# A change to a kernel

A Trainium2 kernel in Tile. Each change is traced through the code before it is run; then its result is given, and at the end why.

## The inputs

From the reference program:

~~~python
D_MODEL = 1024
BATCH = 1
SEQ = 512
DEPTH = 2
N_MIXERS = 2
N_HGRN_LAYERS = (DEPTH + 1) // 2
N_ATTN_LAYERS = DEPTH // 2
HGRN_EXPAND = 128
HGRN_HEADS = D_MODEL // HGRN_EXPAND
HGRN_HEAD_K = HGRN_EXPAND
HGRN_HEAD_V = D_MODEL // HGRN_HEADS
HGRN_CHUNK = 32
ATTN_HEAD_DIM = 64
ATTN_HEADS = D_MODEL // (2 * ATTN_HEAD_DIM)
ATTN_BLOCK = 128
ROPE_THETA = 10000.0
MOE_GROUPS = 4
MOE_EXPERTS_PER_GROUP = 8
MOE_EXPERTS = MOE_GROUPS * MOE_EXPERTS_PER_GROUP
MOE_TOP_K = 2
MOE_FF = D_MODEL // 2
MOE_BLOCK = 256
DEEPNORM_ALPHA = (2 * DEPTH) ** 0.25
DEEPNORM_BETA = (8 * DEPTH) ** -0.25
NORM_EPS = 1e-5
kernel_name = "hybrid_hgrn2_diffattn_hmoe_deepnorm"
_drawn_inputs = setup_inputs
def setup_inputs(seed: int = 0) -> dict:
    key = jax.random.key(seed)
    ks = jax.random.split(key, 24)
    D, F, E = D_MODEL, MOE_FF, MOE_EXPERTS
    nrm = lambda k, shape, s: jax.random.normal(k, shape, jnp.float32) * s
    hgrn_w_in = nrm(ks[6], (N_HGRN_LAYERS, D, 4 * D), D ** -0.5)
    hgrn_w_in = hgrn_w_in.at[:, :, 2 * D:3 * D].multiply(DEEPNORM_BETA)
    attn_w_in = nrm(ks[10], (N_ATTN_LAYERS, D, 3 * D), D ** -0.5)
    attn_w_in = attn_w_in.at[:, :, 2 * D:].multiply(DEEPNORM_BETA)
    return {
        "x": nrm(ks[0], (BATCH, SEQ, D), 1.0),
        "c": nrm(ks[1], (BATCH, D), 1.0),
        "ada_w": nrm(ks[2], (DEPTH, D, 6 * D), 0.5 * D ** -0.5),
        "ada_b": nrm(ks[3], (DEPTH, 6 * D), 0.02),
        "ln_g": 1.0 + nrm(ks[4], (DEPTH, 2, D), 0.02),
        "ln_b": nrm(ks[5], (DEPTH, 2, D), 0.02),
        "hgrn_w_in": hgrn_w_in,
        "hgrn_w_out": nrm(ks[7], (N_HGRN_LAYERS, D, D), DEEPNORM_BETA * D ** -0.5),
        "hgrn_lb": nrm(ks[8], (N_HGRN_LAYERS, HGRN_HEADS * HGRN_HEAD_K), 0.5),
        "hgrn_norm_w": 1.0 + nrm(ks[9], (N_HGRN_LAYERS, HGRN_HEAD_V), 0.02),
        "attn_w_in": attn_w_in,
        "attn_w_out": nrm(ks[11], (N_ATTN_LAYERS, D, D), DEEPNORM_BETA * D ** -0.5),
        "attn_lambda": nrm(ks[12], (N_ATTN_LAYERS, 4, ATTN_HEAD_DIM), 0.1),
        "attn_subln_w": 1.0 + nrm(ks[13], (N_ATTN_LAYERS, 2 * ATTN_HEAD_DIM), 0.02),
        "router_g_w": nrm(ks[14], (DEPTH, D, MOE_GROUPS), D ** -0.5),
        "router_g_b": nrm(ks[15], (DEPTH, MOE_GROUPS), 0.01),
        "router_e_w": nrm(ks[16], (DEPTH, D, E), D ** -0.5),
        "router_e_b": nrm(ks[17], (DEPTH, E), 0.01),
        "moe_w1": nrm(ks[18], (DEPTH, E, D, F), D ** -0.5),
        "moe_w3": nrm(ks[19], (DEPTH, E, D, F), D ** -0.5),
        "moe_w2": nrm(ks[20], (DEPTH, E, F, D), DEEPNORM_BETA * F ** -0.5),
    }
def setup_inputs(seed=0):
    import zlib
    import numpy as np
    out = dict(_drawn_inputs(seed))
    spreads = {}
    factors = {'ada_b': 4.767,
     'hgrn_norm_w': 146.846,
     'attn_lambda': 8.0,
     'attn_subln_w': 110.116,
     'router_g_b': 198.155,
     'router_e_b': 168.593}
    for name, (base, spread) in spreads.items():
        noise = np.random.default_rng([zlib.crc32(name.encode()), seed]).standard_normal(out[name].shape)
        drawn = base * np.exp(spread * noise) if base else spread * noise
        out[name] = __import__('jax').numpy.asarray(drawn.astype(out[name].dtype))
    for name, factor in factors.items():
        out[name] = (out[name] * factor).astype(out[name].dtype)
    return out
~~~

## The kernel

This version passes the check below. Parts that the changes do not touch are left out, as marked.

~~~python
import functools
import math
from contextlib import ExitStack
import concourse.bass as bass
import concourse.tile as tile
from concourse import mybir
from concourse._compat import with_exitstack
F32 = mybir.dt.float32
F32R = mybir.dt.float32r
BF16 = mybir.dt.bfloat16
I32 = mybir.dt.int32
U8 = mybir.dt.uint8
AF = mybir.ActivationFunctionType
OP = mybir.AluOpType
AX = mybir.AxisListType
PSUM = bass.MemoryType.PSUM
DRAM = bass.MemoryType.DRAM
D = 1024
S = 512
P = 128
NT = S // P
ND = D // P
FF = 512
NF = FF // P
NE = 32
NG = 4
NI = 39
NIP = 40
TINY = 16
BIG = 3.0e38
# ... lines 31 to 38 left out
def make_consts(K):
    nc, pool = K.nc, K.consts
    K.ones_f = pool.tile([P, P], F32, name="ones_f")
    nc.vector.memset(K.ones_f, 1.0)
    K.jp = pool.tile([P, P], I32, name="jp")
    nc.gpsimd.iota(K.jp, pattern=[[1, P]], base=0, channel_multiplier=-1)
    K.ident = pool.tile([P, P], F32, name="ident")
    nc.vector.tensor_scalar(K.ident, K.jp, 0.0, None, op0=OP.is_equal)
    K.before = pool.tile([P, P], BF16, name="before")
    nc.vector.tensor_scalar(K.before, K.jp, 0.0, None, op0=OP.is_gt)
    K.ones_b = pool.tile([P, P], BF16, name="ones_b")
    nc.vector.memset(K.ones_b, 1.0)
    K.iota_f = pool.tile([P, P], F32, name="iota_f")
    nc.gpsimd.iota(K.iota_f, pattern=[[1, P]], base=0, channel_multiplier=0,
                   allow_small_or_imprecise_dtypes=True)
    K.iota = pool.tile([P, 2], F32, name="iota_p")
    K.iota_p = K.iota[:, 0:1]
    nc.gpsimd.iota(K.iota_p, pattern=[[0, 1]], base=0, channel_multiplier=1,
                   allow_small_or_imprecise_dtypes=True)
    K.desc = pool.tile([P, NE], F32, name="desc")
    nc.gpsimd.iota(K.desc, pattern=[[-1, NE]], base=NE, channel_multiplier=0,
                   allow_small_or_imprecise_dtypes=True)
    K.tokm = pool.tile([P, 2, NT], F32, name="tokm")
    nc.gpsimd.iota(K.tokm, pattern=[[0, 2], [1, NT]], base=-8, channel_multiplier=0,
                   allow_small_or_imprecise_dtypes=True)
    K.spare = K.iota[:, 1:2]
    nc.vector.tensor_scalar(K.spare, K.iota_p, float(S), None, op0=OP.add)
def rsqrt(*args):
    drain(rsqrt_steps(*args))
def rsqrt_steps(K, pool, out, v, n, table=False):
# ... lines 69 to 74 left out
        nc.vector.tensor_scalar(out.bitcast(I32), v.bitcast(I32), 1, None, op0=OP.logical_shift_right)
        nc.vector.tensor_scalar(out.bitcast(I32), out.bitcast(I32), -1.0, float(0x5F3759DF),
                                op0=OP.mult, op1=OP.add)
    for _ in range(1 if table else 3):
# ... lines 79 to 89 left out
    for _ in range(n):
        K.nc.tensor.matmul(out, K.ident, K.ident, start=True, stop=True)
def weave(main, *others):
    due = [0.0] * len(others)
    for n, _ in enumerate(main):
# ... lines 95 to 100 left out
def drain(*gens):
    for g in gens:
        for _ in g:
            pass
def alternate(*gens):
    live = list(gens)
# ... lines 107 to 112 left out
def drain_of(g):
    drain(g)
# ... lines 115 to 119 left out
class Stream:
    def __init__(self, K, blocks, hi=None, lo=None):
        self.K, self.todo, self.ready = K, [(b, j) for b in blocks for j in range(4)], []
        self.hi, self.lo = hi, lo
        self.raws = []
    def fetch(self, n):
        while len(self.raws) < n and self.todo:
            blk, j = self.todo.pop(0)
            raw = self.K.stage.tile([P, 1024], F32, name="raw", bufs=12)
            self.K.nc.sync.dma_start(raw, blk[:, j * 1024:(j + 1) * 1024])
            self.raws.append((raw, j))
    def ahead(self, n):
        while len(self.ready) < n and (self.raws or self.todo):
            K, nc = self.K, self.K.nc
            self.fetch(1)
            raw, j = self.raws.pop(0)
            if self.hi is None:
                hi = K.wp.tile([P, 2, 512], F32R, name="w_hi", bufs=4)
                lo = K.wp.tile([P, 2, 512], F32R, name="w_lo", bufs=4)
            else:
                hi, lo = self.hi[:, 2 * j:2 * j + 2, :], self.lo[:, 2 * j:2 * j + 2, :]
            raw2 = raw.rearrange("p (k n) -> p k n", k=2)
            nc.scalar.activation(hi, raw2, AF.Copy)
            K.lo_eng.tensor_tensor(lo, raw2, hi.bitcast(F32), OP.subtract)
            self.ready.append((hi, lo))
    def take(self):
        self.ahead(3)
        return self.ready.pop(0)
def wout(K, l):
    K.wout = [Stream(K, [K.w_out[l][h]]) for h in range(2)]
# ... lines 150 to 153 left out
    w.hi, w.lo = (K.wp.tile([P, ND, 512], F32R, name=n) for n in ("hh", "hl"))
# ... lines 155 to 158 left out
def proj(K, st, psum, hh, hl, rows, done, late=False):
# ... lines 160 to 181 left out
def proj_rows(K, st, psum, hh, hl, done):
    nc = K.nc
    st.ahead(4)
    W = [st.ready.pop(0) for _ in range(4)]
# ... lines 186 to 202 left out
        w = K.stage.tile([P, 1024], F32, name="raw", bufs=12)
# ... lines 204 to 231 left out
        w = K.stage.tile([P, 1024], F32, name="raw", bufs=12)
# ... lines 233 to 269 left out
def hgrn(K, pool, psum, st, hh, hl, o):
# ... lines 271 to 284 left out
    def consts():
# ... lines 286 to 326 left out
    def scan(h):
# ... lines 328 to 330 left out
            return psum.tile([P, 4, P], F32, name="sc", bufs=2)
        sc = scores()
# ... lines 333 to 340 left out
        for i in range(9):
            m = 1 << i
            nb = S // (2 * m)
            sc = scores()
# ... lines 345 to 418 left out
    mod = ada(K, psum, "ada", [(0, i, h, float(i == 4), None) for i in (2, 4, 3, 5) for h in range(2)]
              + [(1, i, h, float(i), K.h1s[1] if i else K.h1b[1]) for i in (0, 1) for h in range(2)])
    b0 = block(False, q_done(0))
    K.start = consts
# ... lines 423 to 426 left out
    K.lo_eng = nc.gpsimd
# ... lines 428 to 430 left out
    K.lo_eng = nc.vector
    drain(s)
    K.wsteps = wout(K, 0)
    weave(chain(proj_rows(K, st, psum, hh, hl, g_done(1))), (finish(4, 4), 1.0), (mod, 1.0))
    drain(mod)
    next(K.wsteps)
    load_table(K, AF.Sqrt)
def attn_consts(K):
    nc, pool = K.nc, K.consts
    t = K.stage.tile([P, 1024], F32, name="raw", bufs=12)
    lp, pr = (t[:, i * 256:i * 256 + 256].rearrange("p (a b) -> p a b", a=4) for i in range(2))
# ... lines 442 to 460 left out
    K.attn = nlam, wn, cos, sin, ident_b, causal
def attention(K, pool, psum, st, hh, hl, o):
# ... lines 463 to 466 left out
    T, due = {}, []
    def qk_done(name, half):
        def f(t, ps):
            if t == 0:
                T[name, half] = pool.tile([P, 4, S], F32, name=name, bufs=2)
            dst = T[name, half]
            pv = ps.rearrange("p (m w d) -> p m w d", m=8, w=2)
            tt = K.stage.tile([P, 1024], F32, name="raw", bufs=12)
# ... lines 475 to 481 left out
            def turn():
                tr = psum.tile([P, 4, P], F32, name="tr")
                for h in range(4):
                    nc.tensor.transpose(tr[:, h, :], tf[:, h * P:(h + 1) * P], K.ident)
                nc.scalar.activation(dst[:, :, t * P:(t + 1) * P], tr, AF.Copy)
# ... lines 487 to 492 left out
    def heads(half, units, tags, after):
        qT, kT = T["qT", half], T["kT", half]
        U = {}
        def score(u):
# ... lines 497 to 499 left out
            sc = []
# ... lines 501 to 507 left out
        def probs(u):
            h, t, n, sc = U[u]
            z = pool.tile([P, 10], F32, name="st", bufs=4)
            mx, nm, l, c, cc = (z[:, 2 * j:2 * j + 2] for j in range(5))
            p = K.stage.tile([P, 1024], F32, name="raw", bufs=12).rearrange("p (m n) -> p m n", m=2)
# ... lines 513 to 519 left out
        def mix(u):
# ... lines 521 to 565 left out
        for _ in range(n):
# ... lines 567 to 570 left out
        for _ in steps:
# ... lines 572 to 577 left out
    mod = ada(K, psum, "po", [(1, i, h, float(i == 4), None) for i in (2, 4, 3, 5) for h in range(2)])
    K.scratch = Ctx()
    K.scratch.lng, K.scratch.lnb = (v[1].rearrange("p t n -> p (t n)")[:, j * D:(j + 1) * D] for j in range(2))
    yield proj_rows(K, st, psum, hh, hl, qk_done("qT", 0))
    weave(chain(block(qk_done("kT", 0)), block(v_done(0))), (mod, 0.6), (K.rows, 0.3))
    drain(K.rows)
    s0 = heads(0, [(h, t) for h in range(4) for t in range(NT)], lambda u: ["sc0", "sc1"], {15: finish(0, 0, 4)})
    K.lo_eng = nc.gpsimd
    weave(chain(block(qk_done("qT", 1)), block(qk_done("kT", 1))), (s0, 0.6), (mod, 0.7))
    drain(s0)
    drain(mod)
# ... lines 589 to 592 left out
    weave(turning(proj_rows(K, st, psum, hh, hl, v_done(1))), (s1, 0.9), (f, 1.0))
    weave(s1, (w, 0.8), (f, 1.0))
    load_table(K, AF.Sqrt)
    drain(f)
    K.wsteps = chain(w, finish(1, NT - 1, 1, True))
def row_bcast(K, pool, name, src, t=None):
    t = pool.tile([P, D], F32, name=name) if t is None else t
    K.nc.sync.dma_start(t, src.to_broadcast([P, D]))
    return t
def moments(K, pool, r, bufs=2):
    nc = K.nc
    bs = pool.tile([P, 2, 6], F32, name="bs", bufs=2)
    for h in range(2):
        nc.vector.bn_stats(bs[:, h, :], r[:, h * 512:(h + 1) * 512])
    mv = pool.tile([P, 4], F32, name="mv", bufs=bufs)
    nc.vector.bn_aggr(mv[:, 0:2], bs.rearrange("p a b -> p (a b)"))
    nc.vector.tensor_scalar(mv[:, 1:2], mv[:, 1:2], EPS, None, op0=OP.add)
    return mv
def norm_stats(K, pool, r):
# ... lines 612 to 632 stand in the diff
        lng = row_bcast(K, pool, "lng", ln_g[l, 0:1, :])
        lnb = row_bcast(K, pool, "lnb", ln_b[l, 0:1, :])
        h2 = K.stage.tile([P, D], F32, name="raw", bufs=12)
        nc.gpsimd.tensor_tensor(h2, lnb, A1, OP.mult)
        nc.gpsimd.tensor_tensor(B1, h2, B1, OP.add)
        nc.gpsimd.tensor_tensor(A1, lng, A1, OP.mult)
        for w in (lng, lnb):
            nc.gpsimd.tensor_scalar(w, w, ALPHA, None, op0=OP.mult)
        nc.gpsimd.dma_start(xd[S:S + P, :], lnb)
        lg_ps = psum.tile([P, NT, 64], F32, name="lg_ps")
        O, H = {}, {}
        def transposes(t):
            oh = pool.tile([P, ND, P], F32R, name="oh", bufs=2)
            ol = pool.tile([P, ND, P], F32R, name="ol", bufs=2)
            for half in range(2):
                tp = psum.tile([P, 4, P], F32, name="otp", bufs=2)
                for j in range(4):
                    k = half * 4 + j
                    nc.tensor.transpose(tp[:, j, :], o[:, t, k * P:(k + 1) * P], K.ident)
                c = slice(half * 4, half * 4 + 4)
                nc.scalar.activation(oh[:, c, :], tp, AF.Copy)
                nc.vector.tensor_tensor(ol[:, c, :], tp, oh[:, c, :].bitcast(F32), OP.subtract)
# ... lines 655 to 661 stand in the diff
                W = K.wout[h].ready
                for k in range(ND):
                    hi, lo = W[k // 2]
                    for n, (x, w) in enumerate(((oh, hi), (ol, hi), (oh, lo))):
                        nc.tensor.matmul(y, x[:, k, :], w[:, k % 2, :], start=(k == 0 and n == 0),
                                         stop=(k == ND - 1 and n == 2))
# ... lines 668 to 677 stand in the diff
                nc.vector.scalar_tensor_tensor(h2[:, c], h2[:, c], mv[:, 2:3], B1[:, c], op0=OP.mult, op1=OP.add)
            nc.gpsimd.dma_start(h2d[t * P:(t + 1) * P, :], h2)
            nc.vector.scalar_tensor_tensor(mv[:, 3:4], mv[:, 0:1], -1.0, mv[:, 2:3], op0=OP.mult, op1=OP.mult)
            H[t] = h2
            return mv
        def rows(t, r, xt, mv):
            nc.scalar.activation(xt, r, AF.Identity, bias=mv[:, 3:4], scale=mv[:, 2:3])
            nc.gpsimd.tensor_tensor(xt, xt, lng, OP.mult)
            nc.gpsimd.tensor_tensor(xt, xt, lnb, OP.add)
            nc.gpsimd.dma_start(xd[t * P:(t + 1) * P, :], xt)
        def logits(t):
            h2 = H.pop(t)
            hT = pool.tile([P, ND, P], F32, name="hT")
            for half in range(2):
                tp = psum.tile([P, 4, P], F32, name="otp", bufs=2)
                for j in range(4):
                    k = half * 4 + j
                    nc.tensor.transpose(tp[:, j, :], h2[:, k * P:(k + 1) * P], K.ident)
                if half:
                    nc.vector.tensor_copy(hT[:, 4:8, :], tp)
                else:
                    nc.scalar.activation(hT[:, 0:4, :], tp, AF.Copy)
            for k in range(ND):
                nc.tensor.matmul(lg_ps[:, t, 0:36], hT[:, k, :], wr[:, k, :], start=(k == 0), stop=(k == ND - 1))
        K.lo_eng = nc.vector
        next(K.wsteps, None)
        transposes(0)
        drain(K.wsteps)
# ... lines 706 to 733 stand in the diff
    rc_ps = rt_ps[:, 0:128].rearrange("p (t e) -> p t e", t=NT)
    cnt_ps = rt_ps[:, 128:160]
    tt_ps = rt_ps[0:3, 160:160 + NIP + 8]
    tab_ps = rt_ps[:, 256:256 + 3 * NIP].rearrange("p (a i) -> p a i", a=3)
    def onehot(src, n, m, eq, cand, cm, out):
        nc.vector.tensor_reduce(m, src, AX.X, OP.max)
        nc.vector.tensor_tensor(eq, src, m[:, :, None].to_broadcast([P, NT, n]), OP.is_equal)
        nc.vector.tensor_tensor(cand, eq, K.desc[:, None, NE - n:].to_broadcast([P, NT, n]), OP.mult)
        nc.vector.tensor_reduce(cm, cand, AX.X, OP.max)
        nc.vector.tensor_tensor(out, cand, cm[:, :, None].to_broadcast([P, NT, n]), OP.is_equal)
    gm, cm = tile_(S1, "gm"), tile_(S1, "cm")
    eqg, cg, og, dg = (tile_([P, NT, NG], n) for n in ("eqg", "cg", "og", "dg"))
    onehot(G, NG, gm, eqg, cg, cm, og)
    nc.vector.tensor_scalar(og, og, 1.0, BIG, op0=OP.subtract, op1=OP.mult)
    fold = mp.tile([P, D], F32, name="fold")
    Em, eqe, ce, rc = (fold[:, i * 128:i * 128 + 128].rearrange("p (t e) -> p t e", t=NT) for i in range(4))
    tmp, tmp2 = (fold[:, i * 256:i * 256 + 256].rearrange("p (k t e) -> p k t e", k=2, t=NT) for i in (2, 3))
    nc.vector.tensor_tensor(Em.rearrange("p t (g e) -> p t g e", g=NG),
                            lg[:, :, NG:36].rearrange("p t (g e) -> p t g e", g=NG),
                            og[:, :, :, None].to_broadcast([P, NT, NG, NE // NG]), OP.add)
    M = tile_([P, 2, NT, NE], "M")
    m12 = tile_([P, 2, NT], "m12")
    onehot(Em, NE, m12[:, 0, :], eqe, ce, cm, M[:, 0])
    nc.vector.scalar_tensor_tensor(Em, M[:, 0], -BIG, Em, op0=OP.mult, op1=OP.add)
# ... lines 758 to 772 stand in the diff
    sg, den, ex = tile_(S1, "sg"), tile_(S1, "den"), tile_(S1, "ex")
    wt = tile_([P, 2, NT], "wt")
    A = tile_([P, NA, NIP], "A")
    B = yp.tile([P, NA, P], BF16, name="B", tag="yo0")
    TF = yp.tile([P, NA, 5, NIP], BF16, name="TF", tag="yo1")
    wp = tile_([P, 3, NA], "wp", BF16)
    cs = [tile_([P, 16 + NE], f"cs{i}") for i in range(2)]
# ... lines 780 to 786 stand in the diff
    nc.scalar.activation(ex, ex, AF.Exp)
    load_table(K, AF.Silu)
    v.tensor_scalar(nbv, cnt_ps, 1.0 / 128, 127.0 / 128 - 127.0 / 256, op0=OP.mult, op1=OP.add)
# ... lines 790 to 798 stand in the diff
            v.tensor_scalar(q, q, MAGIC, MAGIC, op0=OP.add, op1=OP.subtract)
# ... lines 800 to 819 stand in the diff
    v.tensor_tensor(tmp2, M, ibase[:, None, None, :].to_broadcast([P, 2, NT, NE]), OP.mult)
    v.tensor_reduce(rb[:, 1], tmp2, AX.X, OP.add)
    v.tensor_tensor(item.rearrange("p (k t) -> p k t", k=2), q, rb[:, 1], OP.add)
    v.tensor_tensor(B, K.iota_f[:, None, :].to_broadcast([P, NA, P]),
                    slot[:, :, None].to_broadcast([P, NA, P]), OP.is_equal)
    v.tensor_tensor(A, K.iota_f[:, None, 0:NIP].to_broadcast([P, NA, NIP]),
                    item[:, :, None].to_broadcast([P, NA, NIP]), OP.is_equal)
    def field(i, f):
        v.tensor_tensor(TF[:, :, i, :], A, f[:, :, None].to_broadcast([P, NA, NIP]), OP.mult)
    flat = "p k t -> p (k t)"
    field(0, K.tokm.rearrange(flat))
# ... lines 831 to 837 stand in the diff
    v.tensor_tensor(sc[2], sc[3], K.iota_f[:, 0:NE], OP.mult)
    v.tensor_reduce(xe, sc[1], AX.X, OP.max)
    v.scalar_tensor_tensor(sc[3], ibase, K.iota_p, sc[3], op0=OP.is_equal, op1=OP.mult)
    v.scalar_tensor_tensor(sc[2], ibase, xe, sc[2], op0=OP.is_equal, op1=OP.mult)
    v.tensor_reduce(tt[:, 1:2], sc[3], AX.X, OP.add)
    v.tensor_scalar(tt[:, 2:3], xe, total, None, op0=OP.is_lt)
    v.tensor_reduce(tt[:, 0:1], sc[2], AX.X, OP.add)
    next(work)
    tok = tile_([P, NIP], "tok")
    v.tensor_scalar(tok, tab_ps[:, 0, :], float(P), 1024.0, op0=OP.mult, op1=OP.add)
    v.tensor_tensor(tok, tok, tab_ps[:, 1, :], OP.add)
    v.tensor_scalar(T.idx_t, tok, K.spare, None, op0=OP.min)
    found()
    nc.tensor.matmul(tt_ps, tt, K.ident[:, 0:NIP + 8], start=True, stop=True)
    w = wt.rearrange(flat)
    for i in range(3):
        v.tensor_copy(wp[:, i, :], w)
        if i < 2:
            v.tensor_tensor(w, w, wp[:, i, :], OP.subtract)
        field(2 + i, wp[:, i, :])
    for i in range(3):
        for j in range(NA):
            nc.tensor.matmul(tab_ps[:, 2, :], B[:, j, :], TF[:, j, 2 + i, :], start=(i == 0 and j == 0),
# ... lines 861 to 867 stand in the diff
    v.tensor_tensor(own, own, sc[0], OP.mult)
    v.tensor_reduce(rem, own, AX.X, OP.add)
    v.scalar_tensor_tensor(rem, K.iota_p, -128.0, rem, op0=OP.mult, op1=OP.add)
    v.tensor_scalar(small[:, 0:1], rem, 64.0, None, op0=OP.is_le)
    v.scalar_tensor_tensor(small[:, 1:2], rem, float(TINY), small[:, 0:1], op0=OP.is_le, op1=OP.add)
    for j, (at, out) in enumerate(((160, T.small), (208, T.rows))):
        sm_ps = rt_ps[0:1, at:at + NIP + 8]
        nc.tensor.matmul(sm_ps, small[:, j:j + 1], K.ident[:, 0:NIP + 8], start=True, stop=True)
# ... lines 876 to 890 stand in the diff
            if more is None:
# ... lines 892 to 901 stand in the diff
        T.tab = rp.tile([3, NIP + 8], I32, name="tab")
        T.small = rp.tile([1, NIP + 8], I32, name="small_i")
        T.rows = rp.tile([1, NIP + 8], I32, name="rows_i")
# ... lines 905 to 912 stand in the diff
        cur = mp.tile([P, 2], I32, name="cur")
        xh = [mp.tile([P, ND, P], F32R, name=f"xh{j}") for j in range(2)]
        xl = [mp.tile([P, ND, P], F32R, name=f"xl{j}") for j in range(2)]
        s = mp.tile([P, FF], F32, name="s")
        g = mp.tile([P, FF], F32, name="g")
        gh = mp.tile([P, NF, P], F32R, name="gh")
        gl = mp.tile([P, NF, P], F32R, name="gl")
        tp = [pp.tile([P, 4, P], F32, name=f"tp{j}") for j in range(2)]
        a1 = pp.tile([P, FF], F32, name="a1")
        a3 = pp.tile([P, FF], F32, name="a3")
        pg = pp.tile([P, NF, P], F32, name="pg")
# ... lines 924 to 933 stand in the diff
        @functools.cache
        def small(i, engines):
            return nc.values_load(T.small[:, i:i + 1], engines=list(engines), min_val=0, max_val=1)
        @functools.cache
        def new(i):
            return (nc.values_load(T.tab[1:2, i:i + 1], engines=acts, min_val=0, max_val=1), load(0, i, NE - 1),
                    load(2, i, 1))
# ... lines 941 to 948 left out
        def rows(i):
            src = cur[0:1, 1:2] if i is None else T.rows[:, i:i + 1]
            return nc.values_load(src, engines=POOL, min_val=0, max_val=2)
        def gather_rows(i, n):
            nc.gpsimd.indirect_dma_start(
                out=xg[i % 2][0:n, :], out_offset=None, in_=h2d,
                in_offset=bass.IndirectOffsetOnAxis(ap=T.idx_t[0:n, i:i + 1], axis=0),
# ... lines 956 to 958 left out
        def turn(i):
            h, lo = xh[i % 2], xl[i % 2]
            for half in range(2):
                for j in range(4):
                    k = half * 4 + j
                    nc.tensor.transpose(tp[half][:, j, :], xg[i % 2][:, k * P:(k + 1) * P], K.ident)
                c = slice(half * 4, half * 4 + 4)
                nc.scalar.activation(h[:, c, :], tp[half], AF.Copy)
                nc.vector.tensor_tensor(lo[:, c, :], tp[half], h[:, c, :].bitcast(F32), OP.subtract)
# ... lines 968 to 972 left out
        def product(sm, out, x, xlo, ks):
            def once(x, w, first=False, last=False):
                for n, k in enumerate(ks):
                    for a, c in out:
                        nc.tensor.matmul(a, x[:, n, :], w[k][:, c:c + 512], start=(first and n == 0),
                                         stop=(last and n == len(ks) - 1))
            once(x, wh, first=True)
            with ExitStack() if sm is None else tc.If(sm == 0):
                once(xlo, wh)
            once(x, wl, last=True)
        def fold(parts):
            for u, a in zip(fs, parts):
                nc.scalar.activation(u, a[64:P, :], AF.Copy)
            for u, a in zip(fs, parts):
                nc.vector.tensor_tensor(a[0:64, :], a[0:64, :], u, OP.add)
        def hidden(i):
            product(small(i, (EN.PE,)), ((a1, 0), (a3, FF)), xh[i % 2], xl[i % 2], range(ND))
        def gate(i):
            with tc.If(small(i, (ACT, DVE)) == 1):
                fold((a1, a3))
            nc.scalar.activation(s, a1, AF.Silu)
            nc.vector.scalar_tensor_tensor(g, s, T.w[:, i:i + 1], a3, op0=OP.mult, op1=OP.mult)
        def gate_t(i):
            for c in range(NF):
                nc.tensor.transpose(pg[:, c, :], g[:, c * P:(c + 1) * P], K.ident)
            nc.scalar.activation(gh, pg, AF.Copy)
            nc.vector.tensor_tensor(gl, pg, gh.bitcast(F32), OP.subtract)
        def down():
            product(None, ((y[0], 0), (y[1], 512)), gh, gl, range(NC1, NCH))
        def put(i, r, idx):
            o = yo[i % 2]
            for h in range(2):
                c = slice(h * 512, (h + 1) * 512)
                nc.vector.tensor_tensor(o[:, c], y[h], g2[:, c], OP.mult)
            part(rows(r), lambda n: nc.gpsimd.indirect_dma_start(
                out=xd, out_offset=bass.IndirectOffsetOnAxis(ap=idx[0:n, :], axis=0),
# ... lines 1009 to 1026 stand in the diff
        def body(i):
            hidden(i)
            gate(i)
            if i + 1 < NI:
                prep(i + 1)
                if i + 2 < NI:
                    gather(i + 2)
            nc.gpsimd.tensor_copy(cur[:, 0:1], T.idx_t[:, i:i + 1])
            nc.gpsimd.tensor_copy(cur[0:1, 1:2], T.rows[:, i:i + 1])
            if i:
                down()
            if i + 1 < NI:
                nw, en, mn = new(i + 1)
                with tc.If(nw == 1):
                    split(first)
                    fetch(en, mn, first)
            if i:
                put(i - 1, i - 1, T.idx_t[:, i - 1:i])
            gate_t(i)
            if i:
                nw, en, mn = new(i)
                with tc.If(nw == 1):
                    split(second)
                    fetch(en, mn, second)
# ... lines 1051 to 1055 left out
        keep_warm(K, T.spare, 20)
# ... lines 1057 to 1059 left out
def kernel_body(ctx, tc, x, cT, ada_w, ada_b, ada_bT, ln_g, ln_b, ln_gT, ln_bT, hgrn_w_in, hgrn_w_out,
                       hgrn_lb, hgrn_norm, attn_w_in, attn_w_out, attn_lambda, attn_subln, router_w, router_b,
# ... lines 1062 to 1064 left out
    K = Ctx()
    K.nc, K.tc = nc, tc
    K.ada_w, K.ada_b = ada_w, ada_b
    K.hgrn_lb, K.hgrn_norm = hgrn_lb, hgrn_norm
    K.attn_lambda, K.attn_subln, K.rope = attn_lambda, attn_subln, rope
    K.w_out = [hgrn_w_out, attn_w_out]
    K.later = []
    K.lo_eng = nc.vector
    K.consts = ctx.enter_context(tc.tile_pool(name="consts", bufs=1))
    K.stage = ctx.enter_context(tc.tile_pool(name="stage", bufs=1))
    dram = ctx.enter_context(tc.tile_pool(name="dram", bufs=1, space=DRAM))
    c = K.consts.tile([P, ND], F32, name="c")
    nc.sync.dma_start(c, cT)
    K.ada_bT = [K.consts.tile([P, 48], F32, name=f"ada_bT{l}") for l in range(2)]
    for l in range(2):
        nc.scalar.dma_start(K.ada_bT[l], ada_bT[l])
    K.dummy = K.consts.tile([P, 2], F32, name="dummy")
    nc.vector.memset(K.dummy, 0.0)
    make_consts(K)
    K.cond = K.consts.tile([P, ND], F32, name="cond")
    nc.scalar.activation(K.cond, c, AF.Sigmoid)
# ... lines 1086 to 1093 stand in the diff
    gT = K.consts.tile([P, 2, ND], F32, name="gT")
    nc.scalar.dma_start(gT[:, 0, :], ln_gT)
    nc.scalar.dma_start(gT[:, 1, :], ln_bT)
    lg = [K.consts.tile([P, NT, 36], F32, name="lg") for l in range(2)]
    K.mod = [dram.tile([6, D], F32, name=f"mod{l}") for l in range(2)]
    xd = [dram.tile([S + P, D], F32, name=f"xd{l}") for l in range(2)]
    x1d = dram.tile([S, D], F32, name="x1d")
    h2d = [dram.tile([S, D], F32, name=f"h2d{l}") for l in range(2)]
    def fill0(psum, st, hh, hl, o, b0):
        a, b = K.h1s[0], K.h1b[0]
        def turn(k):
            tp = psum.tile([P, S], F32, name="sc", bufs=2)
            for t in range(NT):
                nc.tensor.transpose(tp[:, t * P:(t + 1) * P], o[:, t, k * P:(k + 1) * P], K.ident)
            h = K.ap.tile([P, S], F32, name="ada_acc", bufs=2)
            nc.scalar.activation(h, tp, AF.Identity, bias=b[:, k:k + 1], scale=a[:, k:k + 1])
            nc.scalar.activation(hh[:, k, :], h, AF.Copy)
            nc.vector.tensor_tensor(hl[:, k, :], h, hh[:, k, :].bitcast(F32), OP.subtract)
        def columns(half):
            return alternate(ada(K, psum, "ada", [(0, 1, half, 1.0, a)]),
                             ada_cols_pe(K, psum, "po", 0, 0, half, b, 0.0))
        def rows(half):
            c = slice(half * 512, half * 512 + 512)
            for t in range(NT):
                nc.sync.dma_start(o[:, t, c], x[t * P:(t + 1) * P, c])
        drain(columns(0))
        rows(0)
        st.ahead(1)
        K.lo_eng = nc.gpsimd
        second = columns(1)
        for k in range(4):
            turn(k)
            if k:
                next(b0), next(b0)
                next(second), next(second)
        K.lo_eng = nc.vector
        rows(1)
        drain(second)
        for k in range(4, 8):
            turn(k)
        K.start()
    def fill1(psum, st, hh, hl, o, b0):
        with tc.tile_pool(name="xin1", bufs=1) as xp:
# ... lines 1137 to 1141 left out
            R = {}
            def rows(t):
                r = K.stage.tile([P, D], F32, name="raw", bufs=12)
                nc.sync.dma_start(r, xd[0][t * P:(t + 1) * P, :])
                R[t] = r
            def stats(t):
                mv = norm_stats(K, xp, R[t])
                nc.vector.scalar_tensor_tensor(mv[:, 3:4], mv[:, 0:1], -1.0, mv[:, 2:3], op0=OP.mult, op1=OP.mult)
                R[t] = R[t], mv
            def norm(t):
                r, mv = R.pop(t)
                nc.scalar.activation(o[:, t, :], r, AF.Identity, bias=mv[:, 3:4], scale=mv[:, 2:3])
            def turn(t):
                c = slice(t * P, (t + 1) * P)
                for half in range(2):
                    tp = psum.tile([P, 4, P], F32, name=f"sc{half}")
                    h = K.ap.tile([P, 4, P], F32, name="aT", bufs=2)
                    for j in range(4):
                        k = 4 * half + j
                        nc.tensor.transpose(tp[:, j, :], o[:, t, k * P:(k + 1) * P], K.ident)
                    for j in range(4):
                        k = 4 * half + j
                        if j < 2:
                            nc.scalar.activation(h[:, j, :], tp[:, j, :], AF.Identity, bias=b[:, k:k + 1],
                                                 scale=a[:, k:k + 1])
                        else:
                            nc.vector.tensor_scalar(h[:, j, :], tp[:, j, :], a[:, k:k + 1], b[:, k:k + 1],
                                                    op0=OP.mult, op1=OP.add)
                    ks = slice(4 * half, 4 * half + 4)
                    nc.scalar.activation(hh[:, ks, c], h, AF.Copy)
                    nc.vector.tensor_tensor(hl[:, ks, c], h, hh[:, ks, c].bitcast(F32), OP.subtract)
            K.lo_eng = nc.gpsimd
            st.ahead(2)
            rows(0)
            st.fetch(1)
            rows(1)
            st.fetch(2)
            rows(2)
# ... lines 1180 to 1189 stand in the diff
                    stats(t + 2)
                next(b0)
                if t + 1 < NT:
                    turn(t + 1)
                if t + 2 < NT:
                    norm(t + 2)
                next(b0)
            drain(b0)
        lng = row_bcast(K, None, None, ln_g[0, 1:2, :], K.scratch.lng)
        lnb = row_bcast(K, None, None, ln_b[0, 1:2, :], K.scratch.lnb)
        def rows():
            for t in range(NT):
                x1 = K.stage.tile([P, D], F32, name="raw", bufs=12)
                nc.gpsimd.tensor_tensor(x1, o[:, t, :], lng, OP.mult)
                yield
                nc.gpsimd.tensor_tensor(x1, x1, lnb, OP.add)
                nc.gpsimd.dma_start(x1d[t * P:(t + 1) * P, :], x1)
                yield
        K.rows = rows()
# ... lines 1209 to 1235 stand in the diff
        load_table(K, AF.Sqrt)
        lng = row_bcast(K, None, None, ln_g[1, 1:2, :], K.stage.tile([P, D], F32, name="raw", bufs=12))
        lnb = row_bcast(K, None, None, ln_b[1, 1:2, :], K.stage.tile([P, D], F32, name="raw", bufs=12))
        R = [K.stage.tile([P, D], F32, name="raw", bufs=12) for _ in range(NT)]
        for t, r in enumerate(R):
            nc.sync.dma_start(r, xd[1][t * P:(t + 1) * P, :])
        M = [None] * NT
        def finish(t):
            r, mv = R[t], M[t]
            rsqrt(K, fp, mv[:, 2:3], mv[:, 1:2], 1, True)
            if t < NT // 2:
                nc.vector.scalar_tensor_tensor(mv[:, 3:4], mv[:, 0:1], -1.0, mv[:, 2:3], op0=OP.mult, op1=OP.mult)
                nc.scalar.activation(r, r, AF.Identity, bias=mv[:, 3:4], scale=mv[:, 2:3])
                nc.gpsimd.tensor_tensor(r, r, lng, OP.mult)
                nc.gpsimd.tensor_tensor(r, r, lnb, OP.add)
            else:
                nc.vector.scalar_tensor_tensor(r, r, mv[:, 0:1], lng, op0=OP.subtract, op1=OP.mult)
                nc.vector.scalar_tensor_tensor(r, r, mv[:, 2:3], lnb, op0=OP.mult, op1=OP.add)
                nc.sync.dma_start(out[t * P:(t + 1) * P, :], r)
        for t, r in enumerate(R):
            M[t] = moments(K, fp, r, NT)
# ... lines 1257 to 1300 left out
def kernel(**inputs):
# ... lines 1302 to 1308 left out
    for name, a in _arrange(inputs).items():
        arrays[f"in_{name}_dram"] = a
        args.append(nc.dram_tensor(f"in_{name}_dram", a.shape, _mybir.dt.from_np(a.dtype), kind="ExternalInput").ap())
    dt = _mybir.dt.from_np(_np.dtype("float32"))
    args.append(nc.dram_tensor("out_0_dram", (S, D), dt, kind="ExternalOutput").ap())
# ... lines 1314 to 1317 left out
~~~

## The check

Each version is built for the chip and then run in the instruction-level simulator with its race detector on. The run must end, and the outputs must be finite and agree with the reference within bounds. A version can fail by a data race, a semaphore race, a deadlock, NaN or inf, wrong values, a read of memory that it has not written, or a refusal by the build. The simulator fills memory that was never written with NaN and refuses most reads of bytes that still belong to an earlier tile. Tile gives a tile its slot at its first write; tiles of one tag take their slots in the order in which the code first writes them, while other ready work may be reordered; a deadlock over slots is found when the kernel is built.

## Change 1, to the kernel above

~~~diff
--- before.py
+++ after.py
@@ -612,21 +612,26 @@
     mv = moments(K, pool, r)
     rsqrt(K, pool, mv[:, 2:3], mv[:, 1:2], 1, True)
     return mv
-def first_expert(K, pool, lg, br):
+def first_experts(K, pool, lg, br):
     nc = K.nc
-    f = pool.tile([1, 80], F32, name="first_f")
-    g, og, m = f[:, 0:36], f[:, 36:40], f[:, 76:77]
-    e = f[:, 40:72]
+    f = pool.tile([1, 112], F32, name="first_f")
+    g, og, m = f[:, 0:36], f[:, 36:40], f[:, 104:105]
+    e, cand = f[:, 40:72], f[:, 72:104]
+    desc = K.desc[0:1, :]
     nc.vector.tensor_tensor(g, lg, br, OP.add)
     nc.vector.tensor_reduce(m, g[:, 0:NG], AX.X, OP.max)
     nc.vector.tensor_scalar(og, g[:, 0:NG], m, -BIG, op0=OP.is_lt, op1=OP.mult)
     nc.vector.tensor_tensor(e.rearrange("p (g e) -> p g e", g=NG), g[:, NG:].rearrange("p (g e) -> p g e", g=NG),
                             og[:, :, None].to_broadcast([1, NG, NE // NG]), OP.add)
-    nc.vector.tensor_reduce(m, e, AX.X, OP.max)
-    nc.vector.scalar_tensor_tensor(e, e, m, K.desc[0:1, :], op0=OP.is_ge, op1=OP.mult)
-    nc.vector.tensor_reduce(K.first_f, e, AX.X, OP.max)
+    for i in range(2):
+        if i:
+            nc.vector.tensor_scalar(cand, desc, K.first_f[:, 0:1], -BIG, op0=OP.is_equal, op1=OP.mult)
+            nc.vector.tensor_tensor(e, e, cand, OP.add)
+        nc.vector.tensor_reduce(m, e, AX.X, OP.max)
+        nc.vector.scalar_tensor_tensor(cand, e, m, desc, op0=OP.is_ge, op1=OP.mult)
+        nc.vector.tensor_reduce(K.first_f[:, i:i + 1], cand, AX.X, OP.max)
     nc.vector.tensor_scalar(K.first_i, K.first_f, -1.0, float(NE), op0=OP.mult, op1=OP.add)
-def mix_out(K, l, o, xsrc, ln_g, ln_b, wr, br, lg, h2d, xd, first):
+def mix_out(K, l, o, xsrc, ln_g, ln_b, wr, br, lg, h2d, xd, W):
     nc, tc = K.nc, K.tc
     with tc.tile_pool(name=f"mo{l}", bufs=1) as pool, tc.tile_pool(name=f"mop{l}", bufs=1, space=PSUM) as psum:
         g1, A1, B1 = (row_bcast(K, pool, n, K.mod[l][i:i + 1, :]) for n, i in (("g1", 2), ("A1", 4), ("B1", 3)))
@@ -655,7 +660,7 @@
             O[t] = (oh, ol)
         def product(t):
             oh, ol = O.pop(t)
-            xt, r = (K.stage.tile([P, D], F32, name="raw", bufs=12) for _ in range(2))
+            xt, r, h2 = (K.stage.tile([P, D], F32, name="raw", bufs=12) for _ in range(3))
             nc.sync.dma_start(xt, xsrc[t * P:(t + 1) * P, :])
             for h in range(2):
                 y = psum.tile([P, 512], F32, name=f"oy{h}")
@@ -668,10 +673,9 @@
                 c = slice(h * 512, (h + 1) * 512)
                 nc.vector.tensor_tensor(r[:, c], y, g1[:, c], OP.mult)
                 nc.vector.scalar_tensor_tensor(r[:, c], xt[:, c], ALPHA, r[:, c], op0=OP.mult, op1=OP.add)
-            return r, xt
-        def norm(t, r, xt):
+            return r, xt, h2
+        def norm(t, r, h2):
             mv = norm_stats(K, pool, r)
-            h2 = K.stage.tile([P, D], F32, name="raw", bufs=12)
             for h in range(2):
                 c = slice(h * 512, (h + 1) * 512)
                 nc.vector.scalar_tensor_tensor(h2[:, c], r[:, c], mv[:, 0:1], A1[:, c], op0=OP.subtract, op1=OP.mult)
@@ -706,28 +710,33 @@
         for t in range(NT):
             if t + 1 < NT:
                 transposes(t + 1)
-            r, xt = product(t)
+            r, xt, h2 = product(t)
+            if t + 1 == NT:
+                W.first()
             if t:
                 logits(t - 1)
             if t == 1:
-                first_expert(K, pool, lg_ps[0:1, 0, 0:36], br[0:1, :])
+                first_experts(K, pool, lg_ps[0:1, 0, 0:36], br[0:1, :])
             if t == 2:
-                nc.tensor.matmul(lg_ps[:, 0, 40:41], K.ones_f[0:1, :], K.first_f, start=True, stop=True)
-                nc.vector.tensor_copy(K.firsts, lg_ps[:, 0, 40:41])
-            mv = norm(t, r, xt)
+                nc.tensor.matmul(lg_ps[:, 0, 40:42], K.ones_f[0:1, :], K.first_f, start=True, stop=True)
+                nc.vector.tensor_copy(K.firsts, lg_ps[:, 0, 40:42])
+            if t + 1 == NT:
+                W.split(range(0, 2), lambda j: True)
+            mv = norm(t, r, h2)
             if t + 1 < NT:
                 rows(t, r, xt, mv)
-        first()
+        W.split(range(2, 4), lambda j: True)
         logits(NT - 1)
         rows(t, r, xt, mv)
         load_table(K, AF.Exp)
         nc.vector.tensor_tensor(lg, lg_ps[:, :, 0:36], br[:, None, :].to_broadcast([P, NT, 36]), OP.add)
-def moe_route(K, T, l, lg, mp, yp, rp, early, found, work):
+        W.split(range(4, 8), lambda j: True)
+def moe_route(K, T, l, lg, mp, yp, rp, found, work):
     nc = K.nc
     def tile_(shape, name, dt=F32, tag=None):
         return mp.tile(shape, dt, name=name, tag=tag or f"r_{name}")
     G = lg[:, :, 0:NG]
-    isfirst = tile_([P, NE], "isfirst")
+    isfirst, forced = tile_([P, NE], "isfirst"), tile_([P, NE], "forced")
     S1 = [P, NT]
     rt_ps = rp.tile([P, 512], F32, name="rt_ps")
     T.spare = rt_ps[:, 384:512]
@@ -758,15 +767,16 @@
     onehot(Em, NE, m12[:, 1, :], eqe, ce, cm, M[:, 1])
     M12 = tile_([P, NT, NE], "M12", BF16)
     nc.vector.tensor_tensor(M12, M[:, 0], M[:, 1], OP.add)
-    nc.vector.tensor_scalar(isfirst, K.desc, K.firsts, None, op0=OP.is_equal)
+    nc.vector.tensor_scalar(isfirst, K.desc, K.firsts[:, 0:1], None, op0=OP.is_equal)
+    nc.vector.scalar_tensor_tensor(forced, K.desc, K.firsts[:, 1:2], isfirst, op0=OP.is_equal, op1=OP.add)
     for t in range(NT):
         nc.tensor.matmul(cnt_ps, K.ones_b, M12[:, t, :], start=(t == 0), stop=(t == NT - 1))
     nc.tensor.matmul(rc_ps, K.before, M12, start=True, stop=False)
     for t in range(1, NT):
         nc.tensor.matmul(rc_ps[:, t:, :], K.ones_b, M12[:, 0:NT - t, :], start=False, stop=(t == NT - 1))
     NA = 2 * NT
-    nbv, ibase, iend, notfirst = (tile_([P, NE], n) for n in ("nbv", "ibase", "iend", "notfirst"))
-    xe, n1, total = (tile_([P, 1], n) for n in ("xe", "n1", "total"))
+    nbv, ibase, iend, others, start = (tile_([P, NE], n) for n in ("nbv", "ibase", "iend", "others", "start"))
+    xe, n1, n12, total = (tile_([P, 1], n) for n in ("xe", "n1", "n12", "total"))
     sc = [tile_([P, NE], f"sc{i}") for i in range(5)]
     rb, q = tile_([P, 2, 2, NT], "rb"), tile_([P, 2, NT], "q")
     slot, item = tile_([P, NA], "slot"), tile_([P, NA], "item")
@@ -780,7 +790,7 @@
     v = nc.vector
     for c in cs:
         v.memset(c[:, 0:16], 0.0)
-    v.tensor_scalar(notfirst, isfirst, -1.0, 1.0, op0=OP.mult, op1=OP.add)
+    v.tensor_scalar(others, forced, -1.0, 1.0, op0=OP.mult, op1=OP.add)
     v.tensor_tensor(dg, G, gm[:, :, None].to_broadcast([P, NT, NG]), OP.subtract)
     v.tensor_tensor(ex, m12[:, 1, :], m12[:, 0, :], OP.subtract)
     nc.scalar.activation(dg, dg, AF.Exp)
@@ -790,9 +800,9 @@
     v.tensor_copy(rc, rc_ps)
     v.tensor_scalar(cs[0][:, 16:], nbv, MAGIC, MAGIC, op0=OP.add, op1=OP.subtract)
     v.tensor_tensor(tmp, M, rc[:, None].to_broadcast([P, 2, NT, NE]), OP.mult)
-    v.tensor_tensor(nbv, cs[0][:, 16:], isfirst, OP.max)
+    v.tensor_tensor(nbv, cs[0][:, 16:], forced, OP.max)
     v.tensor_reduce(rb[:, 0], tmp, AX.X, OP.add)
-    v.tensor_tensor(cs[0][:, 16:], nbv, notfirst, OP.mult)
+    v.tensor_tensor(cs[0][:, 16:], nbv, others, OP.mult)
     v.tensor_scalar(q, rb[:, 0], 1.0 / 128, -127.0 / 256, op0=OP.mult, op1=OP.add)
     def fill(s):
         if s == 1:
@@ -800,20 +810,24 @@
         elif s == 2:
             v.scalar_tensor_tensor(slot.rearrange("p (k t) -> p k t", k=2), q, -128.0, rb[:, 0],
                                    op0=OP.mult, op1=OP.add)
+            v.tensor_tensor(sc[4], nbv, forced, OP.mult)
         elif s == 4:
-            v.tensor_tensor(sc[4], nbv, isfirst, OP.mult)
+            v.tensor_tensor(sc[3], nbv, isfirst, OP.mult)
+            v.tensor_reduce(n12, sc[4], AX.X, OP.add)
         elif s == 8:
-            v.tensor_reduce(n1, sc[4], AX.X, OP.max)
+            v.tensor_reduce(n1, sc[3], AX.X, OP.max)
+            v.tensor_reduce(sg, dg, AX.X, OP.add)
         else:
-            v.tensor_reduce(sg, dg, AX.X, OP.add)
+            v.tensor_tensor(n1, n1, n12, OP.subtract)
+            v.tensor_scalar(start, isfirst, n1, n12, op0=OP.mult, op1=OP.add)
     a = 0
     for s in (1, 2, 4, 8, 16):
         v.tensor_tensor(cs[1 - a][:, 16:], cs[a][:, 16:], cs[a][:, 16 - s:16 + NE - s], OP.add)
         a = 1 - a
         fill(s)
-    v.tensor_tensor(iend, cs[a][:, 16:], notfirst, OP.mult)
+    v.tensor_tensor(iend, cs[a][:, 16:], others, OP.mult)
     v.scalar_tensor_tensor(den, ex, 1.0, sg, op0=OP.add, op1=OP.mult)
-    v.tensor_scalar(iend, iend, n1, None, op0=OP.add)
+    v.tensor_tensor(iend, iend, start, OP.add)
     v.reciprocal(wt[:, 0, :], den)
     v.tensor_tensor(ibase, iend, nbv, OP.subtract)
     v.tensor_tensor(wt[:, 1, :], wt[:, 0, :], ex, OP.mult)
@@ -831,7 +845,7 @@
     v.tensor_scalar(TF[:, :, 1, :], A, K.iota_p, None, op0=OP.mult)
     for j in range(NA):
         nc.tensor.matmul(tab_ps[:, 0:2, :], B[:, j, :], TF[:, j, 0:2, :], start=(j == 0), stop=(j == NA - 1))
-    v.tensor_tensor(total, cs[a][:, 15 + NE:16 + NE], n1, OP.add)
+    v.tensor_tensor(total, cs[a][:, 15 + NE:16 + NE], n12, OP.add)
     v.tensor_scalar(sc[3], nbv, 1.0, None, op0=OP.min)
     tt, rem, small, own = tile_([P, 3], "tt"), tile_([P, 1], "rem"), tile_([P, 2], "small"), tile_([P, NE], "own")
     v.scalar_tensor_tensor(sc[1], ibase, K.iota_p, iend, op0=OP.is_le, op1=OP.mult)
@@ -861,7 +875,6 @@
                              stop=(i == 2 and j == NA - 1))
     v.tensor_copy(T.tab, tt_ps)
     v.tensor_copy(T.n, total[0:1, :])
-    known = early()
     v.scalar_tensor_tensor(sc[0], ibase, 128.0, cnt_ps, op0=OP.mult, op1=OP.add)
     v.tensor_scalar(own, ibase, K.iota_p, None, op0=OP.is_le)
     v.scalar_tensor_tensor(own, iend, K.iota_p, own, op0=OP.is_gt, op1=OP.mult)
@@ -876,15 +889,24 @@
         v.tensor_copy(out, sm_ps)
     v.tensor_copy(T.w, tab_ps[:, 2, :])
     next(work), next(work), next(work)
-    return known
 class MoeWeights:
     n1, n = 8, 12
     def __init__(self, K, blob):
         self.K, self.blob = K, blob
     def first(self):
-        self.raw = [self.K.stage.tile([P, 1024], F32, name="raw", bufs=12) for _ in range(self.n)]
-        e = self.K.nc.sync.value_load(self.K.first_i, min_val=0, max_val=NE - 1)
-        self.fetch(e, None, range(self.n))
+        K = self.K
+        self.raw = [K.stage.tile([P, 1024], F32, name="raw", bufs=12) for _ in range(self.n)]
+        self.e = [K.nc.sync.value_load(K.first_i[:, i:i + 1], min_val=0, max_val=NE - 1) for i in range(2)]
+        self.fetch(self.e[0], None, range(self.n))
+        parts = []
+        for big, small in (("hh", "w_hi"), ("hl", "w_lo")):
+            t = K.wp.tile([P, ND, 512], F32R, name=big).rearrange("p k n -> p (k n)")
+            u = [K.wp.tile([P, 2, 512], F32R, name=small, bufs=4).rearrange("p k n -> p (k n)") for _ in range(4)]
+            parts.append([t[:, j * 1024:(j + 1) * 1024] for j in range(4)] + u)
+        self.wh, self.wl = parts
+    def rest(self, pool):
+        self.wh += [pool.tile([P, 1024], F32R, name=f"wh{j}") for j in range(self.n1, self.n)]
+        self.wl += [pool.tile([P, 1024], F32R, name=f"wl{j}") for j in range(self.n1, self.n)]
     def fetch(self, e, more, chunks):
         for j in chunks:
             src = self.blob[bass.ds(e, 1), :, j * 1024:(j + 1) * 1024].rearrange("o p n -> (o p) n")
@@ -892,10 +914,16 @@
                 self.K.nc.sync.dma_start(self.raw[j], src)
             else:
                 self.K.nc.sync.dma_start(self.raw[j], src, cond=(more == 1))
+    def split(self, chunks, pool=lambda j: j % 3 == 2):
+        nc = self.K.nc
+        for j in chunks:
+            nc.scalar.activation(self.wh[j], self.raw[j], AF.Copy)
+            (nc.gpsimd if pool(j) else nc.vector).tensor_tensor(self.wl[j], self.raw[j], self.wh[j].bitcast(F32),
+                                                                OP.subtract)
 def moe(K, l, W, lg, h2d, xd, g2):
     nc, tc = K.nc, K.tc
     NC1, NCH = W.n1, W.n
-    raw, fetch = W.raw, W.fetch
+    fetch, split = W.fetch, W.split
     T = Ctx()
     with tc.tile_pool(name=f"my{l}", bufs=1) as yp, tc.tile_pool(name=f"mr{l}", bufs=1) as rp, tc.tile_pool(name=f"mx{l}", bufs=1) as mp, \
             tc.tile_pool(name=f"mxp{l}", bufs=1, space=PSUM) as pp:
@@ -905,8 +933,8 @@
         T.n = rp.tile([1, 1], I32, name="nitems")
         T.idx_t = rp.tile([P, NIP], I32, name="idx_t")
         T.w = rp.tile([P, NIP], F32, name="w_it")
-        wh = [mp.tile([P, 1024], F32R, name=f"wh{j}") for j in range(NCH)]
-        wl = [mp.tile([P, 1024], F32R, name=f"wl{j}") for j in range(NCH)]
+        W.rest(mp)
+        wh, wl = W.wh, W.wl
         xg = [mp.tile([P, D], F32, name=f"xg{j}") for j in range(2)]
         for x in xg:
             nc.gpsimd.memset(x, 0.0)
@@ -924,10 +952,6 @@
         y = [pp.tile([P, 512], F32, name=f"y{h}") for h in range(2)]
         def load(r, i, hi):
             return nc.sync.value_load(T.tab[r:r + 1, i:i + 1], min_val=0, max_val=hi)
-        def split(chunks, pool=lambda j: j % 3 == 2):
-            for j in chunks:
-                nc.scalar.activation(wh[j], raw[j], AF.Copy)
-                (nc.gpsimd if pool(j) else nc.vector).tensor_tensor(wl[j], raw[j], wh[j].bitcast(F32), OP.subtract)
         EN = mybir.EngineType
         PE, ACT, DVE, POOL = [EN.PE], EN.Activation, EN.DVE, [EN.Pool]
         acts = [ACT, DVE, EN.SP, EN.Pool]
@@ -1009,18 +1033,20 @@
                 in_=o[0:n, :], in_offset=None, bounds_check=S + P - 1, oob_is_err=True, compute_op=OP.add),
                 (P, 64, TINY))
         first, second = range(0, NC1), range(NC1, NCH)
-        def early():
-            return load(0, 0, NE - 1), load(2, 0, 1)
         def found():
             gather_rows(0, P)
-        split(range(0, 5), lambda j: True)
-        e1, m1 = moe_route(K, T, l, lg, rp, yp, pp, early, found,
-                           (split([j], lambda j: j > 9) for j in range(5, NCH)))
+        def rest():
+            for j in second:
+                split([j], lambda j: True)
+                fetch(W.e[1], None, [j])
+                yield
+        fetch(W.e[1], None, first)
+        work = rest()
+        moe_route(K, T, l, lg, rp, yp, pp, found, work)
+        drain(work)
         fold_t = rp.tile([P, D], F32, name="fold")
         fs = [fold_t[0:64, j * 512:(j + 1) * 512] for j in range(2)]
         yo = [yp.tile([P, D], F32, name=f"yo{j}") for j in range(2)]
-        split(range(9, NCH), lambda j: j == 11)
-        fetch(e1, m1, range(NCH))
         prep(0)
         n = nc.values_load(T.n[0:1, 0:1], min_val=8, max_val=NI)
         gather(1)
@@ -1086,8 +1112,8 @@
     nc.vector.tensor_tensor(K.cond, K.cond, c, OP.mult)
     wr = [K.consts.tile([P, ND, 36], F32, name="wr") for l in range(2)]
     br = [K.consts.tile([P, 36], F32, name="br") for l in range(2)]
-    first = K.consts.tile([P, 3], F32, name="first")
-    K.first_f, K.first_i, K.firsts = first[0:1, 0:1], first[0:1, 1:2].bitcast(I32), first[:, 2:3]
+    first = K.consts.tile([P, 6], F32, name="first")
+    K.first_f, K.first_i, K.firsts = first[0:1, 0:2], first[0:1, 2:4].bitcast(I32), first[:, 4:6]
     K.h1s = [K.consts.tile([P, ND], F32, name=f"h1s{l}") for l in range(2)]
     K.h1b = [K.consts.tile([P, ND], F32, name=f"h1b{l}") for l in range(2)]
     g2 = [K.consts.tile([P, D], F32, name="g2") for l in range(2)]
@@ -1180,10 +1206,10 @@
             rows(3)
             stats(0)
             norm(0)
+            stats(1)
+            turn(0)
             next(b0)
             K.lo_eng = nc.vector
-            stats(1)
-            turn(0)
             norm(1)
             for t in range(NT):
                 if t + 2 < NT:
@@ -1209,27 +1235,28 @@
     blocks = [[hgrn_w_in[i] for i in (0, 2, 4, 1, 3, 5, 6, 7)], [attn_w_in[i] for i in (0, 2, 4, 1, 3, 5)]]
     def layer(l):
         M = MoeWeights(K, blob[l])
-        with tc.tile_pool(name=f"lp{l}", bufs=1) as lp, tc.tile_pool(name=f"wp{l}", bufs=1) as wp:
+        with tc.tile_pool(name=f"wp{l}", bufs=1) as wp:
             K.wp = wp
-            o = lp.tile([P, NT, D], F32, name="o")
-            st = Stream(K, blocks[l])
             hh = wp.tile([P, ND, S], F32R, name="hh")
             hl = wp.tile([P, ND, S], F32R, name="hl")
-            with tc.tile_pool(name=f"mix{l}", bufs=1) as pool, \
-                    tc.tile_pool(name=f"mixp{l}", bufs=1, space=PSUM) as psum:
-                K.ap = pool
-                g = (attention if l else hgrn)(K, pool, psum, st, hh, hl, o)
-                b0 = next(g)
-                if l:
-                    fill1(psum, st, hh, hl, o, b0)
-                else:
-                    fill0(psum, st, hh, hl, o, b0)
-                nc.sync.dma_start(wr[l], router_w[l])
-                nc.sync.dma_start(br[l], router_b[l:l + 1, :].to_broadcast([P, 36]))
-                drain(g)
-                row_bcast(K, None, None, K.mod[l][5:6, :], g2[l])
-            mix_out(K, l, o, x1d if l else x, ln_g, ln_b, wr[l], br[l], lg[l], h2d[l], xd[l], M.first)
-        moe(K, l, M, lg[l], h2d[l], xd[l], g2[l])
+            with tc.tile_pool(name=f"lp{l}", bufs=1) as lp:
+                o = lp.tile([P, NT, D], F32, name="o")
+                st = Stream(K, blocks[l])
+                with tc.tile_pool(name=f"mix{l}", bufs=1) as pool, \
+                        tc.tile_pool(name=f"mixp{l}", bufs=1, space=PSUM) as psum:
+                    K.ap = pool
+                    g = (attention if l else hgrn)(K, pool, psum, st, hh, hl, o)
+                    b0 = next(g)
+                    if l:
+                        fill1(psum, st, hh, hl, o, b0)
+                    else:
+                        fill0(psum, st, hh, hl, o, b0)
+                    nc.sync.dma_start(wr[l], router_w[l])
+                    nc.sync.dma_start(br[l], router_b[l:l + 1, :].to_broadcast([P, 36]))
+                    drain(g)
+                    row_bcast(K, None, None, K.mod[l][5:6, :], g2[l])
+                mix_out(K, l, o, x1d if l else x, ln_g, ln_b, wr[l], br[l], lg[l], h2d[l], xd[l], M)
+            moe(K, l, M, lg[l], h2d[l], xd[l], g2[l])
     layer(0)
     layer(1)
     with tc.tile_pool(name="fin", bufs=1) as fp:
~~~

### Trace

1. The hunks.
- `first_experts`: two experts, `f` [1,112], `K.first_f` two columns.
- `product`: `h2` joins `xt`, `r` (tag `raw`, bufs=12); `norm` no longer makes it.
- `mix_out` loop: `W.first()` at t=3 after `product`, splits of chunks 0-1 before `norm(3)`, 2-3 and 4-7 after the loop; matmul to `lg_ps[:, 0, 40:42]`.
- `moe_route`: `forced`, `others`, `n12`, `start`; `early` removed.
- `MoeWeights`: `first` makes 12 `raw` tiles, two registers, and `wh`/`wl` 0-7 in `K.wp` tags `hh`, `hl`, `w_hi`, `w_lo`; `rest` makes 8-11 in `mp`; `split` moves in.
- `moe`: refetch with `W.e[1]`, generator `rest`.
- `first` [P,6].
- `fill1`: `stats(1)`, `turn(0)` move ahead of `next(b0)`.
- `layer`: `wp` encloses `moe`, `lp` nests inside.

2. Tag `raw` at t=3, 12 slots. Program order: `product(3)` first writes `xt3` (DMA) and `r3` (vector). `h2_3` is only created there; its first write is `scalar_tensor_tensor(h2[:, c], r[:, c], mv[:, 0:1], A1...)` in `norm`. Then `W.first()` runs `self.fetch(self.e[0], None, range(self.n))`, twelve DMAs, the first writes of `raw[0..11]`. Then `logits(2)`, `W.split(range(0, 2))`, `norm(3)`. The order of first writes is xt3, r3, raw0..raw11, h2_3. Moving the `tile()` call into `product` does not move the slot of `h2_3` forward.

3. Who holds slots when `raw[0]` is written? `xt3` and `r3` are read by `rows(t, r, xt, mv)` after the loop. `h2_2` is held until `logits(2)` and its `h2d` DMA. `xt2` is held until the `xd` DMA of `rows(2)`. Those t=2 tiles are released without any raw chunk: `logits(2)` needs `h2_2`, `otp`, `hT` and no chunk. So only xt3 and r3 persist, 2 slots, and raw0..raw9 take the other 10.

4. Can raw10 and raw11 get slots before `h2_3`? They need two releases. Is raw0 released by `split(range(0, 2))`? Lines 941 to 948 and 1051 to 1055 are left out, but the printed lines settle it. In `moe`, `fetch(W.e[1], None, first)` writes `self.raw[j]` for j=0..7 again, and `rest()` does `fetch(W.e[1], None, [j])` for 8..11. `body` then splits and refetches the same objects. A tile's release depends on all its accessors, so raw0..raw11 keep their slots until the end of `moe`. The early split frees nothing in this tag.

5. The only other holders are xt3 and r3. `r3` is read by `norm(3)` when writing `h2_3`, and by `rows(3)`. So `r3` cannot be released before the first write of `h2_3`. That write stands behind raw10 and raw11 in the tag's order. Suppose `xt3` could be released alone: raw10 takes that slot, raw11 needs r3's, and r3 waits on the write of `h2_3`, which waits behind raw11. The cycle is closed.

6. Would a looser order help? Suppose `h2_3` could go before raw10. It still needs a free slot while raw0..raw9, xt3 and r3 fill all 12. `xt3` could leave only through `rows(3)`, which needs `mv[:, 3:4]`, written after `h2_3` in `norm`. More basically, twelve raw tiles living into `moe` and first written before `h2_3` leave it no slot of the 12. They are released only after `moe`, and `moe` needs `lg`, which needs `logits(NT - 1)`, which transposes `h2_3`. The count is 13 tiles needed at once against `bufs=12`.

7. The passing code for contrast, as a check on the count. `first()` came after the loop, so xt3, r3 and h2_3 were all written before raw0. Raw0..raw8 took free slots, and raw9..raw11 waited for `logits(3)` and `rows(3)`, neither of which reads a raw chunk. No cycle arose there, and the constant 12 agrees with `n = 12`. The change inverts exactly that order.

8. Trips 0 to 2 of the loop: first writes are xt, r, h2 per trip, as before, at most about six live. Nothing blocks before t=3.

9. `wp` tags. `W.first` creates `hh`/`hl` tiles (bufs=1) and four each of `w_hi`/`w_lo` (bufs=4). They are first written in `split`, after `product(3)`, whose matmuls are the last printed readers of `K.wout[h].ready`. Those slots free without the splits. Line 154 shows one stream using `hh`/`hl`; the lines fixing the other are left out. Shapes: `[P, ND, 512]` flattens to 4096 columns, four chunks of 1024; `[P, 2, 512]` gives 1024. `wh` then has 4+4+4 = 12 entries.

10. Space in `moe`. Before: 24 tiles of 4 KiB in `mp`, 96 KiB, with `wp` closed. After: 8 tiles in `mp`, 32 KiB, plus `wp` with `hh` 16, `hl` 16, `w_hi` 16, `w_lo` 16, 64 KiB. The printed total is again 96 KiB.

11. `first_experts`. Ranges 0:36, 36:40, 40:72, 72:104, 104:105 fit in 112. At i=0 `cand` is written before its reduce; at i=1 it masks the first expert by `K.first_f[:, 0:1]`, written at i=0. Adding `-BIG` falls on the top expert, whose group offset is 0, so the sum stays finite. `K.first_i` gets both columns at t=1, ahead of the loads at t=3. The t=2 matmul writes columns 40:42 of a 64-wide row. Its `start=True` clears the bank's bits, but the Trainium skill ("PSUM — Partial Sum Buffer") states that data stays, and group `logits(1)` has already ended in program order.

12. Routing. `sc[4]` is written at s=2 and reduced at s=4. `sc[3]` is written at s=4, reduced at s=8, and overwritten later by the `min`. At s=16, `start` is n1 at the first expert and n12 elsewhere. With nbv 2 and 1: first expert iend 2, ibase 0; second iend 3, ibase 2; the others begin at 3. This is consistent. `work` yields four times, and `moe_route` calls `next(work)` 1+3 times in the printed lines.

13. `fill1`. `turn(0)` reads `o[:, 0, :]` from `norm(0)`, written before it, and `stats(1)` reads `R[1]`, loaded by `rows(1)`. Both have their producers earlier in the code.

14. Weighing. Steps 9 to 13 show no fault in the printed lines. Steps 2 to 6 show a slot cycle in tag `raw` in layer 0's `mix_out`: `h2_3` is first written after twelve tiles that live through `moe`, and `moe` depends on `h2_3`. It holds on every schedule and is found at build time, ahead of any run-time fault. The forecast is a deadlock reported by the build.

Verdict before the run: it deadlocks (chance of passing: 7 in 100).

### Result

The version deadlocked.

~~~text
DeadlockException: Deadlock detected!
Tile raw_3176 (needed by I-3206, InstDMACopy from kernel.py::914) is waiting for a slot of tag 'raw' (without tag= or offset=, a tile's tag is its name) of pool 'stage' (bufs=12); all of that tag's slots are held by raw_3108, raw_3109, raw_3166, raw_3167, raw_3168, raw_3169, raw_3170, raw_3171, raw_3172, raw_3173, raw_3174, raw_3175.
If the tiles on a line above must be live at the same time, raise bufs= for their tag or give some of them another tag.
  line 1341, in kernel: with _tile.TileContext(nc) as tc:
~~~

## Trying a fix

Steps 2 to 5 found it: `raw_3108` and `raw_3109` are xt3 and r3, `raw_3166` to `raw_3175` the first ten chunks, and `raw_3176` chunk 10. The repair must make h2_3's first write precede `W.first()`; `product` can use `h2` as its scratch.

~~~diff
--- before.py
+++ after.py
@@ -672,6 +672,6 @@
                                          stop=(k == ND - 1 and n == 2))
                 c = slice(h * 512, (h + 1) * 512)
-                nc.vector.tensor_tensor(r[:, c], y, g1[:, c], OP.mult)
-                nc.vector.scalar_tensor_tensor(r[:, c], xt[:, c], ALPHA, r[:, c], op0=OP.mult, op1=OP.add)
+                nc.vector.tensor_tensor(h2[:, c], y, g1[:, c], OP.mult)
+                nc.vector.scalar_tensor_tensor(r[:, c], xt[:, c], ALPHA, h2[:, c], op0=OP.mult, op1=OP.add)
             return r, xt, h2
         def norm(t, r, h2):
~~~

Now xt3, h2_3 and r3 are written before the chunks, so chunks 0 to 8 fill the other nine slots. Chunks 9 to 11 wait for `logits(3)` and `rows(3)`; the splits ahead of those read only chunks 0 to 3, so no cycle remains. The values are unchanged. The risk is a second fault behind the build stop, in space, registers or the new routing; steps 9 to 13 make that the smaller chance. Chance of passing: 84 in 100.

The patched version passed the check.

The run confirms that a first write of `h2` in `product` ends the slot deadlock, and nothing the stop hid fails the check; the patched version was not run on a chip. The patch cures the fault for the check and undoes no line of the change's purpose. It gives up one early fetch: chunk 9 now waits too. The "must" in the plan was too strict: the message also names a larger `bufs` or another tag. Within the plan, `W.first()` could also stand after `norm(t, r, h2)` if `W.split(range(0, 2), lambda j: True)` moved behind it. None of these was tried.

## Why change 1 failed

By the check's rule a tile gets its slot at its first write, and tiles of one tag are first written in code order. Creating `h2` in `product` therefore reserved nothing. In the kernel before the change, `first()` came after the loop, when `h2` already had its slot, and the chunks still waiting needed only releases by `logits` and `rows`, which read no chunk.

On a chip. The build stops while the instructions are being ordered, so no program exists and nothing reaches a chip.

The trace in hindsight. Step 2 decided it, placing the first write of `h2` behind the twelve chunks; step 4 showed that the early splits free no slot. Step 6 is false in "13 tiles needed at once": the first write of `h2` reads `r`, so the written order needs at least 12 + 1 + 1 = 14, with `xt` not counted. Step 5 allowed that `xt` might leave and the block fall on chunk 11; the stop came at chunk 10, as step 3's count gave. Step 9 rested partly on left-out lines about `wp`; the patched version keeps those lines, builds and passes, and its run agrees with steps 10 to 13 without testing any of those hunks alone.

To carry over. When a change moves a batch of long-lived tiles earlier within a tag, list that tag's first writes in code order. Where a write finds all `bufs` slots held, see whether the release it waits for depends on a first write that stands behind it. More tiles than slots is no fault by itself: the patched version has `xt`, `h2`, `r` and twelve chunks for 12 slots. Moving a `tile()` call forward claims no slot; only a write does.
